# A change to a kernel

A Trainium2 kernel in raw Bass. Each change is traced through the code before it is run; then its result is given, and at the end why.

## The inputs

From the reference program:

~~~python
D_MODEL = 1024
BATCH = 1
SEQ = 256
DEPTH = 2
GRID_W = 64
CTX_LEN = 256
N_MIXERS = 3
N_MOD = 9
NORM_EPS = 1e-6
D_FF = 2816
FFT_GROUPS = 8
FFT_GROUP_W = D_MODEL // FFT_GROUPS
RET_HEADS = D_MODEL // 256
RET_DK = D_MODEL // RET_HEADS
RET_DV = 2 * RET_DK
RET_HK = RET_HEADS * RET_DK
RET_HV = RET_HEADS * RET_DV
RET_CHUNK = 128
ROPE_BASE = 10000.0
ROPE_FREQS = RET_DK // 4
S5_GROUP = 16
S5_GROUPS = D_MODEL // S5_GROUP
S5_STATE = 64
S5_DT_MIN = 0.001
S5_DT_MAX = 0.1
S5_C_STD = 0.5
N_FNET = (DEPTH + 2) // N_MIXERS
N_RET = (DEPTH + 1) // N_MIXERS
N_S5 = DEPTH // N_MIXERS
D_MIX = D_MODEL
SSD_INNER = D_MIX // 2
SSD_HEAD_DIM = 64
SSD_HEADS = SSD_INNER // SSD_HEAD_DIM
SSD_GROUPS = 2
SSD_STATE = 128
SSD_CONV = 4
SSD_CHUNK = 128
SSD_XBC = SSD_INNER + 2 * SSD_GROUPS * SSD_STATE
POOL_WIDTH = D_MIX // 4
POOL_GROUPS = 4
POOL_GROUP_DIM = POOL_WIDTH // POOL_GROUPS
ATTN_WIDTH = D_MIX - SSD_INNER - POOL_WIDTH
ATTN_HEAD_DIM = 64
ROPE_THETA = 500000.0
def setup_inputs(seed=0):
    out = dict(first_inputs(seed))
    for name, value in second_inputs(seed + 1).items():
        if name != "x":
            out[name + "_2"] = value
    return out
def setup_inputs(seed=0):
    import zlib
    import numpy as np
    out = dict(_drawn_inputs(seed))
    spreads = {}
    factors = {'norm_g': 3.113, 'conv_b_2': 4.713, 'd_skip_2': 2.803}
    for name, (base, spread) in spreads.items():
        noise = np.random.default_rng([zlib.crc32(name.encode()), seed]).standard_normal(out[name].shape)
        drawn = base * np.exp(spread * noise) if base else spread * noise
        out[name] = jnp.asarray(drawn.astype(out[name].dtype))
    for name, factor in factors.items():
        out[name] = (out[name] * factor).astype(out[name].dtype)
    return out
~~~

## The kernel

This version passes the check below. Parts that the changes do not touch are left out, as marked.

~~~python
import math
import numpy as np
import concourse.bass as bass
from concourse import mybir
from contextlib import ExitStack
P = 128
D = 1024
DT = D // P
SEQ = 256
NTOK = 2 * SEQ
DFF = 2816
FT = DFF // P
RING = 4
# ... lines 14 to 31 left out
                ("dt_bias", 8), ("a_log", 8)]
def offsets(fields):
    at, out = 0, {}
    for name, n in fields:
        out[name] = at
        at += n
# ... lines 38 to 43 stand in the diff
        self.name, self.n, self.ks, self.src, self.tokens = name, n, ks, src, tokens
        self.mode, self.act, self.evac, self.k_outer = mode, act, evac, k_outer
        self.rides = rides
        self.more, self.kind = more, "gemm"
        self.holds_last = False
        self.units = 2 * len(ks)
        self.squares = evac in ("resid", "store")
        self.last_half_first = more.get("last_half_first", False)
        self.k_major = k_outer and not self.last_half_first and more.get("view") != "ret"
        self.norm_after = more.get("norm_after", False)
        self.widths = more.get("widths", (UCOLS, UCOLS))
    def order(self, it):
        starts = [sum(self.ks[:i]) for i in range(len(self.ks))]
        if self.last_half_first:
            starts.reverse()
        if self.k_outer and isinstance(it, int) and it == 0:
            return [(p, s, k) for s, k in zip(starts, self.ks) for p in range(2)]
        return [(p, s, k) for p in range(2) for s, k in zip(starts, self.ks)]
    def closes(self, it, pair):
        return 1 + max(u for u, (p, _, _) in enumerate(self.order(it)) if p == pair)
    def counts(self):
        out = {"unit": self.n * self.units, "pair": self.n, "group": len(self.rides),
               "added": sum(DT * group.sides for group in self.rides)}
# ... lines 67 to 73 stand in the diff
class Stage:
    def __init__(self, kind, counts, **more):
        self.kind, self.c, self.more, self.name = kind, counts, more, kind
    def counts(self):
        return self.c
class Group:
    def __init__(self, layer, piece, part):
        self.layer, self.piece, self.part = layer, piece, part
        self.sides = 1 if layer == 1 and (piece == 2 or (piece, part) == (1, 2)) else 2
class Plan:
    def __init__(self, stages, startup):
        gemms = [s for s in stages if isinstance(s, Gemm)]
        self.reader = [("startup", r) for r in range(startup * DT)]
        self.place(gemms[0], range(RING), 0)
        unit, added = 0, 0
        for g, nxt in zip(gemms, gemms[1:] + [None]):
            g.base, total = len(self.reader), g.n * g.units
            g.later, g.ride_at = [], []
            for m in range(total):
                if m + RING < total:
                    g.later.append(len(self.reader))
                    self.reader.append(("main", unit + m + RING))
                elif nxt is not None:
                    self.place(nxt, [m + RING - total], unit + total)
                if m < DT * len(g.rides):
                    added += g.rides[m // DT].sides
                    g.ride_at.append(len(self.reader))
                    self.reader.append(("ride", added - 1))
            unit += total
    def place(self, gemm, units, first):
        if units[0] == 0:
            gemm.lead = []
        for u in units:
            gemm.lead.append(len(self.reader))
            self.reader.append(("main", first + u))
def raw_at(g, it, u):
    if isinstance(it, int):
        m = it * g.units + u
        at = g.lead[m] if m < RING else g.later[m - RING]
        return at % RING, at // RING * 16 + 16
    assert not g.rides
    at = g.base + u - RING
    return at % RING, (it * (g.units // RING)) * 16 + (at // RING * 16 + 16)
def hold_last_splits(stages):
    gemm = None
    for j, s in enumerate(stages):
        if isinstance(s, Gemm):
# ... lines 121 to 127 stand in the diff
            gemm = None
class Tally:
    def __init__(self):
        self.n = {}
    def __getitem__(self, k):
        return self.n.get(k, 0)
    def add(self, stage):
        for k, v in stage.counts().items():
            self.n[k] = self[k] + v
def loop(eng, g, a, b, body):
    if b - a == 1 or g.rides:
        for it in range(a, b):
            body(it)
    elif b > a:
        with eng.Fori(a, b) as i:
# ... lines 143 to 190 left out
def build(nc, T):
# ... lines 192 to 196 left out
    def two_halves(w, second):
        return lambda it, pair, k0, kt: rows(w)[:, k0:k0 + kt,
                                                bass.ds(it * UCOLS + pair * second, UCOLS)]
    def in_turn(w, first=0):
        return lambda it, pair, k0, kt: rows(w)[:, k0:k0 + kt, bass.ds(it * 2 * UCOLS + pair * UCOLS + first, UCOLS)]
    def stats(tokens, source, half=False):
        c = {"stat": 1} if source == "gemm" else {"stat": 1, "sq": 4, "sum": 2}
        return Stage("stats", c, tokens=tokens, source=source, half=half)
    def block1():
# ... lines 206 to 211 left out
        for i in range(2):
            for piece in range(3):
# ... lines 214 to 219 left out
                if piece != 1:
                    j = piece // 2
                    out.append(Gemm("up", FT // 2, [4, 4], two_halves(T["ffn_w_in"][i, j], DFF), tokens, evac="swiglu",
                                    k_outer=True, waits="ulo", wide=True, rides=rides("up", i, piece)))
                    out.append(Gemm("down", 2, [4, 4, 4, 4, 3, 3], in_turn(T["ffn_w_out"][i, j]), tokens, act="g",
                                    evac="resid", waits="g", wide=True, piece=piece, rides=rides("down", i, piece)))
                elif i == 0:
                    out.append(Stage("fourier", {"fl": 16, "xr": DT, "uhi": DT, "ulo": DT}, tokens=tokens, mod=True,
                                     piece=piece))
                    out.append(Gemm("fnet", 2, [4, 4], in_turn(T["fnet_w_out"][0]), tokens, evac="resid",
                                    waits="fl", piece=1))
                else:
                    w = T["ret_w_in"][0]
                    out.append(Gemm("k", 2, [4, 4], in_turn(w, D), NTOK, evac="to_k", k_outer=True, waits="ulo"))
# ... lines 234 to 238 left out
                    out.append(Gemm("ret_out", 2, [4, 4, 4, 4], in_turn(T["ret_w_out"][0]), SEQ, evac="resid",
                                    k_outer=True, waits="heads", view="ret", piece=1))
# ... lines 241 to 243 left out
    def block2(l):
# ... lines 245 to 250 left out
        def ffn(n, pre, post):
            gate, up = w(f"ff{n}_w_gate_2"), w(f"ff{n}_w_up_2")
            pick = lambda it, pair, k0, kt: rows((gate, up)[pair])[:, k0:k0 + kt, bass.ds(it * UCOLS, UCOLS)]
            return [Stage("gain", {"uhi": DT, "ulo": DT, "sq": 4, "sum": 2}, gain=(l, pre)),
                    Gemm("up", 11, [4, 4], pick, SEQ, evac="swiglu", k_outer=True, waits="ulo", norm_after=True,
# ... lines 256 to 259 left out
        return ffn(1, "pre1", "post1") + [
            stats(SEQ, "post"), Stage("apply", {"xr": DT, "uhi": DT, "ulo": DT}, tokens=SEQ, gain=(l, "mix_pre")),
            Gemm("xbc", 2, [4, 4], in_turn(wi, 512), SEQ, evac="to_xbc", k_outer=True, waits="ulo"),
# ... lines 263 to 270 left out
            Gemm("mix_out", 2, [4, 4], in_turn(w("w_out_2")), SEQ, evac="store", waits="mix_lo", k_outer=True,
                 last_half_first=True),
            stats(SEQ, "gemm"), Stage("post", {"post": DT, "px": DT}, gain=(l, "mix_post"))
        ] + ffn(2, "pre2", "post2")
    def follower(stages, j):
        return next((s for s in stages[j + 1:] if isinstance(s, Gemm)), None)
    ctx = ExitStack()
    with ctx:
# ... lines 279 to 283 left out
        def sem(name):
            return ctx.enter_context(nc.semaphore(name))
        h = sb("h", [P, DT, NTOK])
        f_out = h[:, :, SEQ:NTOK]
# ... lines 288 to 293 left out
        ones = sb("ones", [P, P])
        acc = sb("acc", [P, 2, NTOK])
        rstd = sb("rstd", [P, NTOK])
        tmp1, tmp2 = sb("tmp1", [P, 2, NTOK]), sb("tmp2", [P, 2, NTOK])
        vec = sb("vec", [P, VEC_N])
        lvecs = sb("lvecs", [P, LAYERS2 * LAYER_N])
        mod = sb("mod", [P, 3, 24, 2])
# ... lines 301 to 318 left out
        ro = (tmp1[:, :, :].rearrange("p a (b n) -> p (a b) n", n=SEQ), f_out[:, 4:8, :])
        past_decay, rotated = f_out[:, 0:2, :], f_out[:, 2:4, :]
# ... lines 321 to 339 left out
        small_fields, _ = offsets([(n, 16) for n in """dt_in neg_abs e_dt s_den s_dt s2 series log1p dt da neg_a
                                                       acs mx neg_mx sums inv""".split()])
        def sm(name):
            return small[:, small_fields[name]:small_fields[name] + 16].rearrange("p (b n) -> p b n", b=2)
        ps = ctx.enter_context(nc.psum_tensor("ps", [P, 8, 512], f32))
        STAT, RIDE_BANK, APART = 4, 5, 6
# ... lines 346 to 351 left out
        lo_ready = sem("lo_ready")
        unit_used = sem("unit_used")
# ... lines 354 to 364 left out
        setup_ready = sem("setup_ready")
        cond_ready = sem("cond_ready")
        startup_used = sem("startup_used")
        startup_turned = sem("startup_turned")
        ride_added = sem("ride_added")
        ride_summed = sem("ride_summed")
# ... lines 371 to 376 stand in the diff
        scaled_ready = sem("scaled_ready")
        u_hi_ready = sem("u_hi_ready")
        u_lo_ready = sem("u_lo_ready")
        g_hi_ready = sem("g_hi_ready")
        g_lo_ready = sem("g_lo_ready")
# ... lines 382 to 452 left out
        raw_landed = [sem(f"raw_landed{i}") for i in range(RING)]
        read = (banks01_read, banks23_read)
# ... lines 455 to 460 left out
        def begun(value):
            return not isinstance(value, int) or value > 0
        class Order:
            def __init__(self, eng, sem):
                self.eng, self.sem, self.n = eng, sem, 0
            def link(self, ins):
                self.n = self.n + 1
                ins.then_inc(self.sem, 1)
                self.eng.wait_ge(self.sem, self.n)
        def operand(g, k):
            if g.more.get("view") == "ret":
                return [ret_view(x)[:, k, :] for x in (u_hi_flat, u_lo_flat)]
            if g.act == "u":
                return [x[:, k, tokens_at(g.tokens, g.more.get("both"))] for x in (u_hi, u_lo)]
# ... lines 475 to 477 left out
        def ride_src(group, k):
            return rows(T["w_mod"][group.layer])[:, k, (3 * group.piece + group.part) * D:
                                                 (3 * group.piece + group.part + 1) * D]
        def sp_slot_free(sp, at):
            if at >= RING:
                reader, index = plan.reader[at - RING]
                sp.wait_ge({"main": lo_ready, "ride": ride_added, "startup": startup_used}[reader], index + 1)
        def sp_main(sp, g, t, it, u):
            pair, k0, kt = g.order(it)[u]
            slot, landed = raw_at(g, it, u)
            m = it * g.units + u
            if isinstance(it, int):
                sp_slot_free(sp, g.lead[m] if m < RING else g.later[m - RING])
            else:
                sp.wait_ge(lo_ready, m + t["unit"] - RING + 1)
            dst = raw[:, slot, 0:kt * g.widths[pair]].rearrange("p (k n) -> p k n", k=kt)
            sp.dma_start(dst, g.src(it, pair, k0, kt)).then_inc(raw_landed[slot], 16)
        def sp_ride(sp, at, group, k):
            sp_slot_free(sp, at)
            sp.dma_start(raw[:, at % RING, 0:D], ride_src(group, k)).then_inc(raw_landed[at % RING], 16)
        def sp_startup(sp, first_gemm):
            for r in range(DT * len(STARTUP)):
                sp_ride(sp, r, Group(*STARTUP[r // DT]), r % DT)
            for u in range(RING):
                sp_main(sp, first_gemm, {"unit": 0}, 0, u)
        def sp_gemm(sp, g, t, nxt):
            t_next = {"unit": t["unit"] + g.n * g.units}
            def turn(it):
                last = isinstance(it, int) and it == g.n - 1
                for u in range(g.units):
                    v = u + RING
                    if v < g.units:
                        sp_main(sp, g, t, it, v)
                    elif not last:
                        sp_main(sp, g, t, it + 1, v - g.units)
                    elif nxt is not None:
                        sp_main(sp, nxt, t_next, 0, v - g.units)
                    if isinstance(it, int) and it * g.units + u < DT * len(g.rides):
                        r = it * g.units + u
# ... lines 517 to 521 left out
        def sp_tables(sp):
            sp.wait_ge(poolw_zeroed, 1)
            sp.dma_start(tables[:, :], T["tables2"]).then_inc(tables_landed, 16)
            for l in range(LAYERS2):
                for g in range(POOL_GROUPS):
                    r = slice((g % 2) * 64, (g % 2 + 1) * 64)
                    sp.dma_start(poolw[r, 2 * l + g // 2, r], T["pool_w_2"][l, g]).then_inc(poolw_landed, 16)
        def split_hi(act, g, t, it, u):
            m, slot = it * g.units + u + t["unit"], u % RING
            pair, _, kt = g.order(it)[u]
            cols = kt * g.widths[pair]
            raw_slot, landed = raw_at(g, it, u)
            act.wait_ge(raw_landed[raw_slot], landed)
            if begun(m - (RING - 1)):
                act.wait_ge(unit_used, m - (RING - 1))
            act.activation(w_hi[:, slot, unit_at(g, cols)], raw[:, raw_slot, 0:cols], ACT.Copy).then_inc(hi_ready, 1)
        def split_lo(dve, g, t, it, u):
            m, slot = it * g.units + u + t["unit"], u % RING
            pair, _, kt = g.order(it)[u]
            cols = kt * g.widths[pair]
            at = unit_at(g, cols)
            raw_slot, _ = raw_at(g, it, u)
# ... lines 544 to 554 stand in the diff
                        if u == 2:
                            norm(eng, stats(g.tokens, "gemm"), t)
                        evacuate(eng, g, t, it, u - 2)
                    if v < g.units:
                        split(eng, g, t, it, v)
                    elif not last:
                        split(eng, g, t, it + 1, v - g.units)
                    elif nxt is not None and not (g.holds_last and u == g.units - 1):
                        split(eng, nxt, t_next, 0, v - g.units)
                    pair = g.order(it)[u][0]
                    if g.closes(it, pair) == u + 1 and not late:
                        evacuate(eng, g, t, it, pair)
                    if ride and g.rides:
                        ride(eng, g, t, it * g.units + u)
            turn(0)
            if g.n > 1:
                loop(eng, g, 1, g.n - 1, turn)
                turn(g.n - 1)
# ... lines 573 to 576 left out
        def added_through(g, t, r):
            return t["added"] + sum(g.rides[x // DT].sides for x in range(r + 1))
        def dve_ride(dve, g, t, m, order):
            if m < DT * len(g.rides):
# ... lines 581 to 583 left out
                dve.wait_ge(raw_landed[at % RING], at // RING * 16 + 16)
                for s in range(sides):
                    done = added_through(g, t, m) - sides + s
                    if k == 0:
                        ins = dve.tensor_scalar(buffer[:, s, :], raw[:, at % RING, 0:D], cond_cols[:, k, s:s + 1],
                                                None, ALU.mult)
                    else:
                        dve.wait_ge(ride_added, done - sides + 1)
                        ins = dve.scalar_tensor_tensor(buffer[:, s, :], raw[:, at % RING, 0:D],
                                                       cond_cols[:, k, s:s + 1], buffer[:, s, :], ALU.mult, ALU.add)
# ... lines 594 to 619 left out
        def dve_modulation(dve, group, source, order):
            n, part = group.sides, group.part
            m = mod[:, group.piece, 8 * part:8 * part + 8, 0:n]
            bias = vecs("b_mod", group.layer * 72 + group.piece * 24 + 8 * part, DT).unsqueeze(2).to_broadcast([P, DT, n])
            ins = dve.tensor_tensor(m, source, bias, ALU.add)
            if part == 1:
                order.link(ins)
                gain = vecs("norm_g", (group.layer * 3 + group.piece) * 8, 8).unsqueeze(2).to_broadcast([P, DT, n])
                ins = dve.scalar_tensor_tensor(coef[:, group.piece, :, 0:n], m, 1.0, gain, ALU.add, ALU.mult)
            elif part == 2 and group.piece != 1:
# ... lines 630 to 632 left out
        def pe_startup(pe, t):
            pe.wait_ge(cond_ready, 1)
            for r in range(DT * len(STARTUP)):
                i, k = r // DT, r % DT
                if r == DT:
                    pe_stats(pe, stats(NTOK, "gemm"), t)
                pe.wait_ge(raw_landed[r % RING], r // RING * 16 + 16)
                for q in range(4):
                    ins = pe.matmul(ps[32 * q:32 * q + 32, RIDE_BANK + i, 0:SEQ], cond_cols[:, k, :],
                                    in_blocks32(raw[:, r % RING, 0:D])[:, q, :, :], start=k == 0, stop=k == DT - 1)
# ... lines 643 to 653 left out
        def complete(eng, g, t, it, pair):
            if begun(it * g.units + t["unit"] + g.closes(it, pair)):
                eng.wait_ge(unit_used, it * g.units + t["unit"] + g.closes(it, pair))
        def first_bank(g, it, pair):
            return APART if g.k_major and it_is_first(it) and pair == 0 else 2 * pair
# ... lines 659 to 664 stand in the diff
            if g.evac == "swiglu":
                if pair == 0:
                    if g.norm_after:
                        act.wait_ge(a_normed, it + t["normed"] + 1)
                        act.activation(tmp1[:, :, 0:g.tokens], tmp1[:, :, 0:g.tokens], ACT.Silu).then_inc(done, 1)
                    else:
                        complete(act, g, t, it, 0)
                        if begun(it + t["pair"]):
                            act.wait_ge(banks23_read, it + t["pair"])
                        act.activation(tmp1[:, :, 0:g.tokens], blocks(g, it, 0), ACT.Silu).then_inc(done, 1)
                else:
                    act.wait_ge(banks23_read, it + t["pair"] + 1)
                    hi = g_hi if g.more["wide"] else g2_hi
                    at = tokens_at(g.tokens) if g.more["wide"] else slice(0, g.tokens)
# ... lines 679 to 681 left out
            if g.squares:
                act.wait_ge(done, it + t["pair"] + 1)
                act_square(act, f_out if g.evac == "store" else h, g.tokens, 2 * it + pair, t)
                return
            complete(act, g, t, it, pair)
            func = ACT.Silu if g.evac in ("to_gate", "to_z") else ACT.Copy
            if g.evac == "to_v":
                src = ps[:, 2 * pair:2 * pair + 2, :].rearrange("p b (c n) -> p (b c) n", c=2)
                dst = rv[:, :, bass.ds(it * 2 * UCOLS + pair * UCOLS, UCOLS)]
            elif g.evac == "to_pool_v":
# ... lines 692 to 696 left out
            elif g.evac == "to_q_k":
                src, dst = blocks(g, it, pair), qk[:, 2 * pair:2 * pair + 2, :]
            elif g.evac == "to_xbc":
                src, dst = blocks(g, it, pair), xpad[:, tile2, 3:3 + SEQ]
            else:
                to = {"to_q": rq, "to_k": rk, "to_gate": rg, "to_z": zs}[g.evac]
                src, dst = blocks(g, it, pair), to[:, tile2, 0:g.tokens]
            act.activation(dst, src, func).then_inc(done, 1)
        def dve_evacuate(dve, g, t, it, pair):
            done = read[pair]
            if g.evac == "swiglu":
                per_token = rstd[:, 0:g.tokens].unsqueeze(1).to_broadcast([P, 2, g.tokens])
                if pair == 0 and g.norm_after:
                    complete(dve, g, t, it, 0)
                    if it_is_first(it):
                        dve.wait_ge(rstd_ready, t["stat"] + 1)
                    if begun(it + t["pair"]):
                        dve.wait_ge(banks23_read, it + t["pair"])
                    dve.tensor_tensor(tmp1[:, :, 0:g.tokens], blocks(g, it, 0), per_token, ALU.mult
                                      ).then_inc(a_normed, 1)
                if pair == 1:
                    complete(dve, g, t, it, 1)
                    if begun(it + t["g"]):
# ... lines 720 to 726 left out
                    dve.tensor_tensor(tmp2[:, :, 0:g.tokens], b, tmp1[:, :, 0:g.tokens], ALU.mult
                                      ).then_inc(done, 1)
                    dve.wait_ge(g_hi_ready, it + t["g"] + 1)
                    hi, lo = (g_hi, g_lo) if g.more["wide"] else (g2_hi, g2_lo)
                    two = bass.ds(it * 2, 2)
                    at = tokens_at(g.tokens) if g.more["wide"] else slice(0, g.tokens)
                    dve.tensor_tensor(lo[:, two, at], tmp2[:, :, 0:g.tokens],
# ... lines 734 to 752 stand in the diff
                return
            evacuated = it + t["pair"]
            if pair == 0 and g.k_major and it_is_second(it):
                evacuated = evacuated - 1
            if begun(evacuated):
                pe.wait_ge(read[pair], evacuated)
        def pe_block(pe, g, it, u, pair, b, k0, k, first, last):
            slot, cols = u % RING, slice(k * UCOLS + b * P, k * UCOLS + b * P + P)
            hi, lo = operand(g, k0 + k)
            out = ps[:, first_bank(g, it, pair) + b, 0:g.tokens]
            pe.matmul(out, w_hi[:, slot, cols], hi, start=first, stop=False)
            pe.matmul(out, w_hi[:, slot, cols], lo, start=False, stop=False)
            return pe.matmul(out, w_lo[:, slot, cols], hi, start=False, stop=last)
        def pe_tokens_unit(pe, g, t, it, u, pair, k0, kt):
            slot, width = u % RING, g.widths[pair]
            base = unit_at(g, kt * width).start
            in_bank = 512 // width
            for tb in range(g.tokens // P):
                at = (tb % in_bank) * width
                out = ps[:, 2 * pair + tb // in_bank, at:at + width]
                for k in range(kt):
                    if tb == 0 and it_is_first(it):
                        arrived(pe, g, t, k0 + k)
                    hi, lo = [x[:, tb * P:(tb + 1) * P] for x in operand(g, k0 + k)]
                    cols = slice(base + k * width, base + (k + 1) * width)
                    for n, (a, w) in enumerate(((hi, w_hi), (hi, w_lo), (lo, w_hi))):
                        ins = pe.matmul(out, a, w[:, slot, cols],
                                        start=k0 + k == 0 and n == 0 and at == 0,
                                        stop=k0 + k == sum(g.ks) - 1 and n == 2, skip_group_check=True)
            ins.then_inc(unit_used, 1)
        def pe_feature_unit(pe, g, t, it, u, pair, k0, kt):
            begins, ends = (sum(g.ks) - kt, 0) if g.last_half_first else (0, sum(g.ks) - kt)
            for b in range(2):
                for k in range(kt):
                    if b == 0 and it_is_first(it):
                        arrived(pe, g, t, k0 + k)
                    ins = pe_block(pe, g, it, u, pair, b, k0, k, k0 == begins and k == 0, k0 == ends and k == kt - 1)
                    if b == 1 and k == kt - 1:
                        ins.then_inc(unit_used, 1)
                    if g.rides:
                        pe_ride_sum(pe, g, t, it * g.units + u, b * kt + k)
        def pe_both_pairs(pe, g, t, it, u, k0, kt):
            if k0 == 0:
                for pair in range(2):
                    pe_banks_free(pe, g, t, it, pair)
            pe.wait_ge(lo_ready, it * g.units + u + t["unit"] + 2)
            for k in range(kt):
                arrived(pe, g, t, k0 + k)
                for pair in range(2):
                    for b in range(2):
# ... lines 803 to 811 stand in the diff
                        if g.norm_after and pair == 1 and k0 + kt == sum(g.ks):
                            pe_stats(pe, stats(g.tokens, "gemm"), t)
                        continue
                    if k0 == (sum(g.ks) - kt if g.last_half_first else 0):
                        pe_banks_free(pe, g, t, it, pair)
                    pe.wait_ge(lo_ready, it * g.units + u + t["unit"] + 1)
                    if g.mode == "tokens":
                        pe_tokens_unit(pe, g, t, it, u, pair, k0, kt)
                    else:
                        pe_feature_unit(pe, g, t, it, u, pair, k0, kt)
                    if g.more.get("waits") == "heads" and it_is_first(it) and u in (0, 2):
# ... lines 823 to 829 left out
        def it_is_second(it):
            return isinstance(it, int) and it == 1
        def it_is_first(it):
            return isinstance(it, int) and it == 0
        def arrived(pe, g, t, k):
            what = g.more.get("waits")
            if what == "ulo":
                if begun(t["ulo"] - DT + k + 1):
                    pe.wait_ge(u_lo_ready, t["ulo"] - DT + k + 1)
            elif what == "g" and k in (0, 19, 20):
                if begun(t["g"] - (FT // 2) + k // 2 + 1 if k else t["g"] - 2):
# ... lines 841 to 845 left out
            elif what == "mix_lo" and k == 4 and g.last_half_first:
                pe.wait_ge(mix_lo_ready, t["mix_lo"] - 1)
            elif what == "mix_lo" and k == 0:
                if begun(t["mix_lo"]):
                    pe.wait_ge(mix_lo_ready, t["mix_lo"])
        def act_square(act, source, n, m, t):
            first_pair = isinstance(m, int) and m == 0
            if not first_pair and m >= 2:
                act.wait_ge(sums_ready, t["sum"] + m - 1)
            out = acc if first_pair else tmp1
            act.activation(out[:, :, 0:n], source[:, 2 * m:2 * m + 2, 0:n], ACT.Square
                           ).then_inc(squares_ready, 1)
        def dve_add_squares(dve, n, m, t):
            dve.wait_ge(squares_ready, t["sq"] + m + 1)
            if m == 2:
                dve.wait_ge(sums_ready, t["sum"] + 1)
            dve.tensor_tensor(acc[:, :, 0:n], acc[:, :, 0:n], tmp1[:, :, 0:n], ALU.add).then_inc(sums_ready, 1)
        def act_load_root(act):
            act.activation(root_of_eps[:, :], eps[:, 0:1], ACT.Sqrt)
        def act_stats(act, g, t):
            src, n = g.more["source"], g.more["tokens"]
# ... lines 867 to 870 left out
            four = 4.0 if g.more.get("half") else 1.0
            act.activation(rstd[:, 0:n], ps[:, STAT, 0:n], ACT.Sqrt, scale=four / D,
                           bias=eps[:, 1:2] if four == 4.0 else eps[:, 0:1]).then_inc(root_ready, 1)
            if g.more.get("held"):
                split_hi(act, g.more["held"], t, 0, RING - 1)
        def dve_stats(dve, g, t):
            n = g.more["tokens"]
            if g.more["source"] != "gemm":
                for m in (1, 2):
# ... lines 880 to 893 stand in the diff
            for pair_read in read:
                pe.wait_ge(pair_read, t["pair"] - 1)
            for _ in range(round(us / BUSY_US)):
                pe.matmul(ps[:, APART + 1, 0:P], ones[:, :], ones[:, :], start=True, stop=True)
        def act_apply_tile(act, g, t, k):
            n = g.more["tokens"]
            if g.more.get("mod") and k == 0:
                act.wait_ge(coef_ready, t["group"])
            act.wait_ge(scaled_ready, t["xr"] + k + 1)
            if begun(t["ulo"] + k - 1):
                act.wait_ge(u_lo_ready, t["ulo"] + k - 1)
            for out in (tmp1[:, k % 2, 0:n], u_hi[:, k, tokens_at(n)]):
                if g.more.get("mod"):
                    for s in range(n // SEQ):
                        tok = slice(s * SEQ, (s + 1) * SEQ)
                        ins = act.activation(out[:, tok], tmp2[:, k % 2, tok], ACT.Identity,
                                             scale=coef[:, g.more["piece"], k, s:s + 1],
                                             bias=mod[:, g.more["piece"], k, s:s + 1])
# ... lines 912 to 914 left out
        def act_apply(act, g, t):
            for k in range(DT):
                act_apply_tile(act, g, t, k)
                if g.more.get("lead") and k < RING:
                    split_hi(act, g.more["lead"], t, 0, k)
        def act_gain(act, g, t):
            for k in range(DT):
                if begun(t["post"] - DT + k + 1):
# ... lines 923 to 927 left out
        def dve_gain_tile(dve, g, t, k):
# ... lines 929 to 932 left out
            if k in (3, 5):
                dve_add_squares(dve, SEQ, k // 2, t)
        def dve_held(dve, g, t):
            if g.more.get("held"):
                split_lo(dve, g.more["held"], t, 0, RING - 1)
        def dve_scaled(dve, g, t, k):
            n = g.more["tokens"]
            if k == 0 and begun(t["stat"]):
                dve.wait_ge(rstd_ready, t["stat"])
            if begun(t["uhi"] + k - 1):
                dve.wait_ge(u_hi_ready, t["uhi"] + k - 1)
            dve.tensor_tensor(tmp2[:, k % 2, 0:n], h[:, k, 0:n], rstd[:, 0:n], ALU.mult).then_inc(scaled_ready, 1)
        def dve_apply_tile(dve, g, t, k):
# ... lines 946 to 950 left out
            dve.tensor_tensor(u_lo[:, k, at], tmp1[:, k % 2, 0:n], u_hi[:, k, at].bitcast(f32),
                              ALU.subtract).then_inc(u_lo_ready, 1)
        def dve_apply(dve, g, t):
            dve_scaled(dve, g, t, 0)
            for k in range(DT):
                dve_apply_tile(dve, g, t, k)
                if g.more.get("lead") and k < RING:
                    split_lo(dve, g.more["lead"], t, 0, k)
                if k == 2:
                    dve_held(dve, g, t)
        def dve_post(dve, g, t, gain=None):
            if begun(t["stat"]):
                dve.wait_ge(rstd_ready, t["stat"])
            for k in range(DT + 3):
                if k < DT:
                    if begun(t["post"] + k - 1):
# ... lines 967 to 1008 left out
        def pe_fourier(pe, t):
            def step1(j):
# ... lines 1011 to 1016 left out
                for tb in range(2):
                    tok = slice(s * SEQ + tb * P, s * SEQ + (tb + 1) * P)
# ... lines 1019 to 1040 left out
        def act_fourier(act, g, t):
# ... lines 1042 to 1052 left out
            for j in range(16):
# ... lines 1054 to 1057 left out
                tile, tok = j // 2, slice((j % 2) * SEQ, (j % 2 + 1) * SEQ)
                act.wait_ge(f_ready, j + 1)
                act.activation(u_hi[:, tile, tok], ps[:, j % 2, 0:SEQ], ACT.Copy).then_inc(f_hi_ready, 1)
        def dve_fourier(dve, g, t):
# ... lines 1062 to 1074 left out
            for j in range(16):
# ... lines 1076 to 1079 left out
                tile, tok = j // 2, slice((j % 2) * SEQ, (j % 2 + 1) * SEQ)
# ... lines 1081 to 1159 left out
        def act_retention(act, t):
# ... lines 1161 to 1166 left out
            def root(hd):
                act.wait_ge(centred_ready, hd + 1)
                act.activation(rt, ro[hd % 2], ACT.Square).then_inc(head_squares_ready, 1)
# ... lines 1170 to 1206 left out
        def dve_retention(dve, t, order):
            def rotate(hd, i):
# ... lines 1209 to 1215 left out
                dve.tensor_tensor(rope_pair(hd, i), rope_pair(hd, i), rotated, ALU.add).then_inc(roped, 1)
# ... lines 1217 to 1239 left out
            def norm(hd):
# ... lines 1241 to 1272 left out
        def pe_mixer(pe, t, l):
# ... lines 1274 to 1313 left out
            def sums(x):
# ... lines 1315 to 1389 left out
        def act_mixer(act, l):
# ... lines 1391 to 1408 left out
            def squares(x):
                act.wait_ge(y_gated, l * 4 + x + 1)
                act.activation(y_squares[:, x, :], mixf[:, x, :], ACT.Square).then_inc(ssd_squares_ready, 1)
# ... lines 1412 to 1462 left out
        def dve_mixer(dve, l, order):
# ... lines 1464 to 1483 left out
            def split(a, b, n):
                dve.wait_ge(mix_hi_ready, RET_HEADS + 3 * l + n)
                at = tokens_at(SEQ)
                dve.tensor_tensor(u_lo[:, a:b, at], mixf[:, a:b, :], u_hi[:, a:b, at].bitcast(f32),
                                  ALU.subtract).then_inc(mix_lo_ready, 1)
# ... lines 1489 to 1511 left out
            def weigh(x):
# ... lines 1513 to 1520 left out
                order.link(dve.reciprocal(sm("inv")[:, x % 2, 0:2], sm("sums")[:, x % 2, 0:2]))
# ... lines 1522 to 1525 left out
            def gate(x):
                dve.wait_ge(head_y_ready, l * SSD_HEADS + 2 * x + 2)
                order.link(dve.scalar_tensor_tensor(mixf[:, x, :], cx[:, x, :], lv(l, "d_skip", x),
                                                    ps[:, x % 2, (x // 2) * SEQ:(x // 2 + 1) * SEQ],
                                                    ALU.mult, ALU.add))
# ... lines 1531 to 1540 left out
            split(6, 8, 2)
# ... lines 1542 to 1547 left out
            split(0, 4, 3)
        first = block1()
        second = [stage for l in range(LAYERS2) for stage in block2(l)]
        whole = first + second
        hold_last_splits(whole)
        plan = Plan(whole, len(STARTUP))
        next(s for s in first if s.kind == "apply").more["lead"] = follower(first, -1)
        block = ctx.enter_context(nc.Block())
        @block.sync
        def _(sp):
            t = Tally()
            sp.dma_start(h[:, :, :], rows(T["xT"])).then_inc(x_landed, 16)
            sp_startup(sp, follower(whole, -1))
            for j, g in enumerate(whole):
                if isinstance(g, Gemm):
                    sp_gemm(sp, g, t, follower(whole, j))
                t.add(g)
                if g is follower(second, -1):
                    sp_tables(sp)
            if begun(t["post"]):
# ... lines 1568 to 1571 left out
        def _(pool):
            pool.memset(ones[:, :], 1.0)
# ... lines 1574 to 1581 left out
        def _(act):
            act.dma_start(cond[:, :, :], T["cond"]).then_inc(cond_landed, 16)
            act.dma_start(vec[:, :], T["vec"]).then_inc(vec_landed, 16)
            act.dma_start(lvecs[:, :], T["layer_vecs"]).then_inc(lvec_landed, 16)
            act.wait_ge(cond_landed, 16)
            act.wait_ge(setup_ready, 1)
            act.activation(cond_cols[:, :, 0:2], cond[:, :, :], ACT.Silu).then_inc(cond_ready, 1)
            t = Tally()
            for j, g in enumerate(first):
# ... lines 1591 to 1597 stand in the diff
                        act_square(act, h, NTOK, m, t)
                    act_load_root(act)
                elif g.kind == "stats":
                    act_stats(act, g, t)
                elif g.kind == "apply":
                    if g.more["piece"] == 1:
# ... lines 1604 to 1611 left out
                    act_decay_rates(act)
                elif g.kind == "retention":
                    act_retention(act, t)
                t.add(g)
            act.wait_ge(lvec_landed, 16)
            for j, g in enumerate(second):
# ... lines 1618 to 1624 stand in the diff
                    act_apply(act, g, t)
                elif g.kind == "gain":
                    act_gain(act, g, t)
                elif g.kind == "conv":
                    act_conv(act, g.more["layer"], g.more["half"])
                elif g.kind == "steps":
# ... lines 1631 to 1633 left out
                t.add(g)
        @block.vector
        def _(dve):
            order = Order(dve, dve_order)
            ride = lambda eng, g, t, m: dve_ride(eng, g, t, m, order)
            t = Tally()
            dve.wait_ge(vec_landed, 16)
# ... lines 1641 to 1647 stand in the diff
                elif g.kind == "stats":
                    dve_stats(dve, g, t)
                elif g.kind == "startup":
                    dve_startup(dve, order)
                elif g.kind == "apply":
                    dve_apply(dve, g, t)
# ... lines 1654 to 1656 left out
                    dve_decay_rates(dve, order)
                elif g.kind == "retention":
                    dve_retention(dve, t, order)
                elif g.kind == "final":
                    dve_final(dve, g, t, second[0])
# ... lines 1662 to 1668 stand in the diff
                    dve_apply(dve, g, t)
                elif g.kind == "post":
                    behind = second[j + 1] if j + 1 < len(second) and second[j + 1].kind == "gain" else None
                    dve_post(dve, g, t, behind)
                elif g.kind == "conv":
# ... lines 1674 to 1678 left out
                t.add(g)
        @block.tensor
        def _(pe):
            t = Tally()
            pe.wait_ge(setup_ready, 1)
            for g in first:
                if isinstance(g, Gemm):
                    pe_gemm(pe, g, t)
                elif g.kind == "stats" and t["startup"]:
# ... lines 1688 to 1695 left out
                t.add(g)
            for j, g in enumerate(second):
                if isinstance(g, Gemm):
                    pe_gemm(pe, g, t)
                elif g.kind == "stats":
                    pe_stats(pe, g, t)
                    if follower(second, j) is not None:
                        pe_keep_busy(pe, t, 4.0 if g.more["source"] == "post" or second[j + 2].kind == "gain" else 9.5)
                elif g.kind == "mixer":
                    pe_mixer(pe, t, g.more["layer"])
                t.add(g)
# ... lines 1707 to 1745 left out
~~~

## The check

Each version is built for the chip and then run in the instruction-level simulator with its race detector on. The run must end, and the outputs must be finite and agree with the reference within bounds. A version can fail by a data race, a semaphore race, a deadlock, NaN or inf, wrong values, a read of memory that it has not written, or a refusal by the build. The simulator fills memory that was never written with NaN and refuses most reads of bytes that still belong to an earlier tile. The race detector takes semaphore waits and drains, with what follows from them, as order. Queue order serves between TensorE's matmuls and transposes, except in the row-tile case below; on another engine it does not order a compute instruction's write after an earlier compute instruction's read, whatever the distance. It also counts as data races, when nothing orders them, two engines on one PSUM bank and 32-partition quadrant, reads included; two matmuls from different row tiles of one tiling mode into one bank and quadrant; and two Pool instructions in which different Q7 cores both read or both write the same 16 partitions, the cores being counted from each operand's start partition. A wait on an engine's compute instruction covers its earlier compute instructions. Most reads of SBUF or PSUM bytes last written under another tensor's name are refused, padding included.

## Change 1, to the kernel above

~~~diff
--- before.py
+++ after.py
@@ -38,6 +38,8 @@
     return out, at
 VEC_AT, VEC_N = offsets(VEC_FIELDS)
 LAYER_AT, LAYER_N = offsets(LAYER_FIELDS)
+def evac_adds(gemm):
+    return gemm.evac == "resid"
 class Gemm:
     def __init__(self, name, n, ks, src, tokens, mode="feature", act="u", evac=None, k_outer=False, rides=(),
                  **more):
@@ -67,7 +69,8 @@
         if self.evac == "swiglu":
             out["g"] = self.n
         if self.squares:
-            out["sq"], out["sum"] = 4, 2
+            out["sq"], out["sum"], out["tail"] = 5, 2, 1
+            out["resid_tail"] = int(evac_adds(self))
         if self.norm_after:
             out["stat"], out["normed"] = 1, self.n
         return out
@@ -121,7 +124,11 @@
             gemm = s
             after = stages[j + 1] if j + 1 < len(stages) else None
             s.holds_last = after is not None and after.kind == "stats" and any(x.kind == "gemm" for x in stages[j + 1:])
-        elif s.kind == "stats" and gemm is not None and gemm.holds_last:
+        elif s.kind == "stats" and gemm is not None and gemm.squares:
+            s.more["begun"] = True
+            if not gemm.holds_last:
+                gemm = None
+                continue
             s.more["held"] = next(x for x in stages[j + 1:] if isinstance(x, Gemm))
             user = next(x for x in stages[j + 1:] if x.kind in ("apply", "fourier", "post", "final"))
             user.more["held"] = s.more["held"]
@@ -371,6 +378,8 @@
         ride_turned = sem("ride_turned")
         squares_ready = sem("squares_ready")
         sums_ready = sem("sums_ready")
+        first_tile_ready = sem("first_tile_ready")
+        first_tile_added = sem("first_tile_added")
         stat_ready = sem("stat_ready")
         root_ready = sem("root_ready")
         rstd_ready = sem("rstd_ready")
@@ -544,11 +553,18 @@
             dve.wait_ge(hi_ready, m + 1)
             dve.tensor_tensor(w_lo[:, slot, at], raw[:, raw_slot, 0:cols], w_hi[:, slot, at].bitcast(f32),
                               ALU.subtract).then_inc(lo_ready, 1)
-        def stream(eng, g, t, nxt, split, evacuate, norm, ride=None):
+        def stream(eng, g, t, nxt, split, evacuate, norm, tail, ride=None, added_squares=None):
             t_next = {"unit": t["unit"] + g.n * g.units}
             def turn(it):
                 last = isinstance(it, int) and it == g.n - 1
                 for u in range(g.units):
+                    if added_squares and g.squares and it_is_second(it) and u in (0, g.closes(it, 0)):
+                        added_squares(eng, g.tokens, 1 if u == 0 else 2, t)
+                    if g.squares and last and u == g.units - 2:
+                        tail(eng, g, t, it, (lambda: split(eng, nxt, t_next, 0, RING - 2)) if nxt else lambda: None)
+                        if nxt is not None and not g.holds_last:
+                            split(eng, nxt, t_next, 0, RING - 1)
+                        return
                     v = u + RING
                     late = g.norm_after and it_is_first(it) and u >= 2
                     if late:
@@ -659,6 +675,51 @@
         def blocks(g, it, pair):
             bank = first_bank(g, it, pair)
             return ps[:, bank:bank + 2, 0:g.tokens]
+        def tail_bank(b):
+            return ps[:, 2 + b, :]
+        def act_tail(act, g, t, it, split_next):
+            source = f_out if g.evac == "store" else h
+            act.wait_ge(sums_ready, t["sum"] + 2)
+            for b in range(2):
+                if g.evac == "store":
+                    if b == 0:
+                        act.wait_ge(first_tile_ready, t["tail"] + 1)
+                    else:
+                        complete(act, g, t, it, 1)
+                    tile = tail_bank(b)[:, 0:g.tokens]
+                else:
+                    if b == 0:
+                        act.wait_ge(first_tile_added, t["resid_tail"] + 1)
+                    else:
+                        act.wait_ge(read[1], t["pair"] + it + 1)
+                    tile = h[:, 6 + b, 0:g.tokens]
+                act.activation(tmp1[:, b, 0:g.tokens], tile, ACT.Square).then_inc(squares_ready, 1)
+                if b == 0:
+                    split_next()
+        def dve_tail(dve, g, t, it, split_next):
+            for b in range(2):
+                if g.evac == "store":
+                    dve.wait_ge(squares_ready, t["sq"] + 4 + b)
+                    ins = dve.tensor_copy(f_out[:, 6 + b, :], tail_bank(b)[:, 0:SEQ])
+                    if b == 0:
+                        split_next()
+                    else:
+                        ins.then_inc(read[1], 1)
+                else:
+                    if b == 0:
+                        dve.wait_ge(first_tile_ready, t["tail"] + 1)
+                    else:
+                        complete(dve, g, t, it, 1)
+                    dve_add_residual(dve, g, 6 + b, tail_bank(b)
+                                     ).then_inc(first_tile_added if b == 0 else read[1], 1)
+                    if b == 1:
+                        split_next()
+        def dve_add_residual(dve, g, tile, bank):
+            for s in range(g.tokens // SEQ):
+                tok = slice(s * SEQ, (s + 1) * SEQ)
+                ins = dve.scalar_tensor_tensor(h[:, tile, tok], bank[:, tok], mod[:, g.more["piece"], 16 + tile, s:s + 1],
+                                               h[:, tile, tok], ALU.mult, ALU.add)
+            return ins
         def act_evacuate(act, g, t, it, pair):
             done = read[pair]
             tile2 = bass.ds(it * 4 + 2 * pair, 2)
@@ -734,19 +795,13 @@
                                       hi[:, two, at].bitcast(f32), ALU.subtract
                                       ).then_inc(g_lo_ready, 1)
                 return
-            if g.squares and 2 * it + pair >= 2:
-                dve_add_squares(dve, g.tokens, 2 * it + pair - 1, t)
             if g.evac == "store":
                 complete(dve, g, t, it, pair)
                 dve.tensor_copy(f_out[:, bass.ds(it * 4 + 2 * pair, 2), :], blocks(g, it, pair)).then_inc(done, 1)
             elif g.evac == "resid":
                 complete(dve, g, t, it, pair)
                 for b in range(2):
-                    for s in range(g.tokens // SEQ):
-                        tile, tok = it * 4 + 2 * pair + b, slice(s * SEQ, (s + 1) * SEQ)
-                        ins = dve.scalar_tensor_tensor(h[:, tile, tok], ps[:, 2 * pair + b, tok],
-                                                       mod[:, g.more["piece"], 16 + tile, s:s + 1], h[:, tile, tok],
-                                                       ALU.mult, ALU.add)
+                    ins = dve_add_residual(dve, g, it * 4 + 2 * pair + b, ps[:, 2 * pair + b, :])
                 ins.then_inc(done, 1)
         def pe_banks_free(pe, g, t, it, pair):
             if g.k_major and it_is_first(it) and pair == 0:
@@ -803,9 +858,30 @@
                         ins = pe_block(pe, g, it, u + pair, pair, b, k0, k, k0 + k == 0, k0 + k == sum(g.ks) - 1)
                     if k == kt - 1:
                         ins.then_inc(unit_used, 1)
+        def pe_tail(pe, g, t, it):
+            last_two = [(u, *g.order(it)[u]) for u in (g.units - 2, g.units - 1)]
+            begins, ends = (sum(g.ks) - g.ks[-1], 0) if g.last_half_first else (0, sum(g.ks) - g.ks[-1])
+            if last_two[0][2] == begins:
+                pe_banks_free(pe, g, t, it, 1)
+            for b in range(2):
+                for u, pair, k0, kt in last_two:
+                    if b == 0:
+                        pe.wait_ge(lo_ready, it * g.units + u + t["unit"] + 1)
+                    for k in range(kt):
+                        ins = pe_block(pe, g, it, u, pair, b, k0, k, k0 == begins and k == 0,
+                                       k0 == ends and k == kt - 1)
+                    if b == 1:
+                        ins.then_inc(unit_used, 1)
+                        if u == g.units - 2:
+                            pe_stat_sums(pe, g.tokens, t["sum"] + 2)
+                if b == 0:
+                    ins.then_inc(first_tile_ready, 1)
         def pe_gemm(pe, g, t):
             def turn(it):
                 for u, (pair, k0, kt) in enumerate(g.order(it)):
+                    if g.squares and u == g.units - 2 and it_is_second(it):
+                        pe_tail(pe, g, t, it)
+                        return
                     if g.k_major and it_is_first(it):
                         if pair == 0:
                             pe_both_pairs(pe, g, t, it, u, k0, kt)
@@ -880,14 +956,20 @@
                     dve_add_squares(dve, n, m, t)
             dve.wait_ge(root_ready, t["stat"] + 1)
             dve.reciprocal(rstd[:, 0:n], rstd[:, 0:n]).then_inc(rstd_ready, 1)
+        def pe_stat_sums(pe, n, sums):
+            pe.wait_ge(sums_ready, sums)
+            for i in range(2):
+                pe.matmul(ps[:, STAT, 0:n], ones[:, :], acc[:, i, 0:n], start=i == 0, stop=False)
         def pe_stats(pe, g, t):
             n, more = g.more["tokens"], g.more["source"] != "gemm"
             sums, squares = (t["sum"] + 2, t["sq"] + 4) if more else (t["sum"], t["sq"])
-            pe.wait_ge(sums_ready, sums)
+            if not g.more.get("begun"):
+                pe_stat_sums(pe, n, sums)
             for i in range(2):
-                pe.matmul(ps[:, STAT, 0:n], ones[:, :], acc[:, i, 0:n], start=i == 0, stop=False)
-            pe.wait_ge(squares_ready, squares)
-            for i in range(2):
+                if g.more.get("begun"):
+                    pe.wait_ge(squares_ready, squares - 1 + i)
+                elif i == 0:
+                    pe.wait_ge(squares_ready, squares)
                 ins = pe.matmul(ps[:, STAT, 0:n], ones[:, :], tmp1[:, i, 0:n], start=False, stop=i == 1)
             ins.then_inc(stat_ready, 1)
         def pe_keep_busy(pe, t, us):
@@ -1591,7 +1673,7 @@
                 if isinstance(g, Gemm):
                     if g.squares:
                         act_load_root(act)
-                    stream(act, g, t, follower(whole, j), split_hi, act_evacuate, act_stats)
+                    stream(act, g, t, follower(whole, j), split_hi, act_evacuate, act_stats, act_tail)
                 elif g.kind == "squares":
                     act.wait_ge(x_landed, 16)
                     for m in range(4):
@@ -1618,7 +1700,7 @@
                 if isinstance(g, Gemm):
                     if g.squares:
                         act_load_root(act)
-                    stream(act, g, t, follower(second, j), split_hi, act_evacuate, act_stats)
+                    stream(act, g, t, follower(second, j), split_hi, act_evacuate, act_stats, act_tail)
                 elif g.kind == "stats":
                     act_stats(act, g, t)
                 elif g.kind == "apply":
@@ -1641,7 +1723,7 @@
             dve.wait_ge(cond_ready, 1)
             for j, g in enumerate(first):
                 if isinstance(g, Gemm):
-                    stream(dve, g, t, follower(whole, j), split_lo, dve_evacuate, dve_stats, ride)
+                    stream(dve, g, t, follower(whole, j), split_lo, dve_evacuate, dve_stats, dve_tail, ride, dve_add_squares)
                 elif g.kind == "squares":
                     for m in (1, 2):
                         dve_add_squares(dve, NTOK, m, t)
@@ -1662,7 +1744,8 @@
                 t.add(g)
             for j, g in enumerate(second):
                 if isinstance(g, Gemm):
-                    stream(dve, g, t, follower(second, j), split_lo, dve_evacuate, dve_stats)
+                    stream(dve, g, t, follower(second, j), split_lo, dve_evacuate, dve_stats, dve_tail,
+                           added_squares=dve_add_squares)
                 elif g.kind == "stats":
                     dve_stats(dve, g, t)
                 elif g.kind == "apply":
~~~

### Trace

1. Hunks in order.
- `evac_adds` is a new helper on `gemm.evac`.
- `Gemm.counts`: sq 4→5, plus `tail` 1 and `resid_tail` 0 or 1.
- `hold_last_splits`: the first stats after a squares GEMM gets `begun`.
- Semaphores `first_tile_ready` and `first_tile_added` are new.
- `stream`: takes `tail` and `added_squares`, and returns early at u = units-2 of the last turn.
- `act_tail`, `dve_tail`, `dve_add_residual`: banks 2 and 3, `tmp1[:, b]`, tiles 6 and 7 of `h` or `f_out`.
- `dve_evacuate`: the square adds are removed and the residual goes through the helper.
- `pe_tail`, and its call in `pe_gemm`: the last two units run bank by bank.
- `pe_stat_sums` and `pe_stats`: the acc matmuls into bank 4 are split off.
- The remaining hunks are call sites.

2. Do squares_ready and sums_ready add up? `act_square` still runs for m = 0, 1, 2, from evacuations (0,0), (0,1), (1,0). The tail adds two, making 5, which equals the new count. A begun `pe_stats` waits `squares - 1 + i`, so 4 of 5 before reading `tmp1[0]` and 5 of 5 before `tmp1[1]`. The sums are m=1 and m=2, two as before. Standalone squares, gain and post stats keep 4 and 2. The ad hoc `stats(g.tokens, "gemm")` of norm_after and startup has no `begun`, so it runs `pe_stat_sums` itself. Counts close.

3. Could `begun` land on a stats whose acc matmuls were not issued? It needs `gemm.squares`, and gemm becomes None after the first stats on either path (the `gemm = None` at the end, or before `continue`). `stats(SEQ, "post")` after ffn would go wrong if reached with gemm still set. The ffn's closing stages are left out; a squares GEMM there needs its own gemm-source stats ahead of `post`, which consumes the state. mix_out is visibly followed by `stats(SEQ, "gemm")`. Closes on the printed structure.

4. When do the DVE adds run? At it=1, u=0: m=1 waits sq+2. ACT made square 1 in turn 0 after read[1] reached pair+1, which DVE gave at the end of turn 0. At u = `closes(1,0)`: m=2 waits sq+3 and sum+1. ACT's square m=2 waits sum+1 before overwriting tmp1, and DVE gave that at u=0. For 12 units, closes is 6 and the tail is at 10; for 8 units, 4 and 6; for 4 units, both are 2. In that last case the add stands above the tail test, so m=2 is added first. No cycle.

5. The PE tail for 12 units: ks [4,4,4,4,3,3] gives last_two k0 = 16 and 19, begins 0, ends 19. Units 6 to 9 opened both banks; the tail continues them with start False and stops at k0=19, k=2. For fnet, k0 = 0 and 4: start at 0, stop at 4. For mix_out the order is 4, 0 with begins 4 and ends 0: start at 4, stop at 0. Banks are freed in the four-unit case by `pe_banks_free(pe, g, t, it, 1)`, waiting read[1] ≥ pair+1; in the longer cases by the ordinary loop at u = units/2. `first_bank` for it=1, pair 1 is 2, matching `tail_bank`. All three product terms are kept, through `pe_block`.

6. Are weight slots reused too soon? unit_used for unit units-2 rises after its b=1 matmuls; its b=0 matmuls are earlier in PE program order, and the Trainium skill's TensorE page states that MATMULs start and complete in program order. The last unit rises after its b=1 blocks. The next GEMM's unit 2 waits unit_used ≥ total-1, and unit 3 waits total. Both last units were split before the tail (v = units-1 at u = units-5, or in turn 0 for four units), so `lo_ready` is met.

7. Resid handshake. PE increments first_tile_ready after bank 2 closes. DVE waits it, adds tile 6 from bank 2 and raises first_tile_added. ACT squares h tile 6 into `tmp1[0]`, then splits hi of the next unit 2, which waits unit_used total-1. PE gives that before its wait on sum+2, itself already met. PE finishes bank 3; DVE passes `complete`, adds tile 7, raises read[1], then splits lo. ACT waits read[1] ≥ pair+2 and squares tile 7. Does DVE's lo split wait on ACT work that waits on DVE? ACT's hi split needs only tile 6. Closed. `t["resid_tail"]` counts only resid GEMMs, as the increments do.

8. Store handshake. ACT waits first_tile_ready, reads bank 2 and gives sq+4. DVE copies bank 2 after that wait, so the two engines never share it. ACT waits unit_used total and reads bank 3, giving sq+5; DVE then copies bank 3 and raises read[1]. PE's next write to banks 2 and 3 waits read[1], which covers the DVE copy of bank 2 and, through sq+5, ACT's reads. While ACT or DVE is on bank 2, PE writes banks 3 and 4. The Trainium skill's PSUM page makes collisions a matter of bank × quadrant, and these banks differ. Operands are legal: one PSUM input each, SBUF outputs.

9. Bank 4 is now opened inside the GEMM. Could ACT's last Sqrt still be reading it? `sum + 2` comes from DVE after waiting ACT's squares of this GEMM, which follow that Sqrt, so the wait covers it. Do later matmuls spoil the open group? Between the acc matmuls and `pe_stats` come only last-unit matmuls into bank 3; by the same PSUM page `first_mm` clears only its own bank. The tmp1 matmuls then accumulate with start False. acc is next overwritten after stat_ready, which follows the PE reads.

10. Is tmp1 overwritten while DVE adds m=2? `act_tail` first waits sum+2. Next users of tmp1 come after stat_ready, hence after both PE reads. Tile 6 of h is written while PE continues bank 3, but PE reads g, u or heads operands; tiles 0 to 5 were already written while the same operands were still needed.

11. What does the early return skip? At units-2 and units-1: the split of next unit 2 (done by split_next), next unit 3 (done unless holds_last, then by held), evacuation of pair 1 (the tail) and `ride`. `pe_tail` also omits `pe_ride_sum`. For down, these are m = 22 and 23, rides only if `DT * len(g.rides)` exceeds 22, meaning three groups. The table behind `rides("down", ...)` and the finishing part of `dve_ride` are left out. With two groups the loads end at m=15. Three would leave ride_added short, stall SP, and hang. Printed lines do not decide this. fnet, ret_out and mix_out have no rides.

12. Builder side: nxt None gives `lambda: None`; `ride` and `dve_add_squares` are passed in signature order; ACT passes no added_squares. t values are integers, and n=2 makes both tail conditions name the same turn in the printed squares GEMMs. `loop` is then called on an empty range.

13. Weighing: counts, waits and banks agree. The riskiest new access is the early read of bank 2 during PE's bank 3 work, closed by `ins.then_inc(first_tile_ready, 1)` and the bank separation. The remaining doubt is the unseen ride schedule of the down GEMMs, which would give a hang. The forecast is a pass.

Verdict before the run: it passes the check (chance of passing: 81 in 100).

### Result

The version passed the check. It also gave the right result on a Trainium2 chip.

## Why change 1 passed

A near version deadlocked:

~~~text
DeadlockException: Deadlock detected!
simulate(): machine quiescent with 44 timeline(s) still parked — deadlock:
  core 0 I-10869: parked on SemWait { wait: SyncWait { sync_type: semaphore, id: 122, ant_name: Some("sums_ready"), wait_mode: sem_ge_imm, wait_value: Some(6), wait_reg: None }, receive_overhead_ns: 29 }
  core 0 I-2100: parked on SemWait { wait: SyncWait { sync_type: semaphore, id: 122, ant_name: Some("sums_ready"), wait_mode: sem_ge_imm, wait_value: Some(6), wait_reg: N
~~~

From that version to this one:

~~~diff
--- before.py
+++ after.py
@@ -559,4 +559,6 @@
                 last = isinstance(it, int) and it == g.n - 1
                 for u in range(g.units):
+                    if added_squares and g.squares and it_is_second(it) and u in (0, g.closes(it, 0)):
+                        added_squares(eng, g.tokens, 1 if u == 0 else 2, t)
                     if g.squares and last and u == g.units - 2:
                         tail(eng, g, t, it, (lambda: split(eng, nxt, t_next, 0, RING - 2)) if nxt else lambda: None)
@@ -576,6 +578,4 @@
                     elif nxt is not None and not (g.holds_last and u == g.units - 1):
                         split(eng, nxt, t_next, 0, v - g.units)
-                    if added_squares and g.squares and it_is_second(it) and u in (0, g.closes(it, 0)):
-                        added_squares(eng, g.tokens, 1 if u == 0 else 2, t)
                     pair = g.order(it)[u][0]
                     if g.closes(it, pair) == u + 1 and not late:
~~~

The tightest place is the second square add in a residual or store GEMM of four units. For `Gemm("fnet", 2, [4, 4], ...)` and `mix_out`, `units` is 4 and `g.closes(1, 0)` is 2, so the add of m = 2 and the tail, `u == g.units - 2`, fall on the same u. The passing version runs `added_squares(eng, g.tokens, 1 if u == 0 else 2, t)` above the tail branch, which ends in `return`.

The near version had that call below the branch. At u = 2 DVE entered `dve_tail` without having made the m = 2 add, and the `return` after the tail leaves no later place for it, so the m = 2 increment of `sums_ready` was never given. In `fnet` the tail itself cannot finish either: its `complete` waits for the last unit, whose bank 3 matmuls PE issues only after `pe_stat_sums`. `act_tail` waits `t["sum"] + 2` first, and `pe_stat_sums` waits the same value. The message shows instructions parked on `sums_ready` for 6. Likely this is `fnet`: 2 from the opening squares (their count is left out), 2 from the first `down`, then 4 + 2. That `down` has 12 units, with closes 6 and tail 10, so it was unharmed.

The deciding rule comes from the code: every increment that a tail waits for, unless a tail itself issues it, must be issued before the path that returns. The rest holds because the tail gives two further squares, matching the count of 5, and hands banks 2 and 3 over through `first_tile_ready`, `complete` and `read[1]`.

The trace in hindsight. The forecast was right. Step 4 decided it: for four units "both are 2", and "the add stands above the tail test", which is exactly the line order that the near version lacked. Recounted, 12 units give 6 and 10, and 8 units give 4 and 6.



Step 3 rested on left-out closing stages of the ffn, step 2 on the left-out count of the opening squares, and step 11 on the left-out ride table. The pass settles that `begun` lands on the right stats and that no needed ride is skipped at m = 22 or 23. Step 13 ranked the bank 2 read as the riskiest access, while the near run shows the order checked in step 4 was the tight one.

To carry over. When a loop body gains a branch that returns early, evaluate both trigger indices for the shortest trip count in use, and check that every awaited increment that the return would skip is issued above it, or in the branch ahead of the waits that need it, when they coincide.
